# A change to a kernel

A Trainium2 kernel in Tile for eight cores. Each change is traced through the code before it is run; then its result is given, and at the end why.

## The inputs

From the reference program:

~~~python
D_MODEL = 1024
BATCH = 1
SEQ = 2048
DEPTH = 1
LRU_HEADS = 16
LRU_HEAD_DIM = 64
D_LRU = LRU_HEADS * LRU_HEAD_DIM
SC_GROUPS = 8
SC_GROUP_DIM = 64
D_SC = SC_GROUPS * SC_GROUP_DIM
D_MIX = D_LRU + D_SC
D_IN = 2 * D_LRU + 3 * D_SC
LRU_CONV_WIDTH = 4
SC_CONV_WIDTH = 3
RG_C = 8.0
D_FF = 3 * D_MODEL
FFN_CONV_WIDTH = 3
EPS = 1e-6
kernel_name = "hymba_style_rglru_shortconv_convffn"
_drawn_inputs = setup_float32
def setup_float32(seed: int = 0) -> dict:
    key = jax.random.key(0)
    ks = jax.random.split(key, 20)
    f32 = jnp.float32
    res_scale = (2.0 * DEPTH) ** -0.5
    x = jax.random.normal(ks[0], (BATCH, SEQ, D_MODEL), f32)
    norm1_g = 1.0 + 0.02 * jax.random.normal(ks[1], (DEPTH, D_MODEL), f32)
    w_in = jax.random.normal(ks[2], (DEPTH, D_MODEL, D_IN), f32) * D_MODEL ** -0.5
    lru_conv_w = jax.random.normal(ks[3], (DEPTH, LRU_CONV_WIDTH, D_LRU), f32) * LRU_CONV_WIDTH ** -0.5
    lru_conv_b = 0.02 * jax.random.normal(ks[4], (DEPTH, D_LRU), f32)
    lru_wa = jax.random.normal(ks[5], (DEPTH, LRU_HEADS, LRU_HEAD_DIM, LRU_HEAD_DIM), f32) * LRU_HEAD_DIM ** -0.5
    lru_ba = 0.02 * jax.random.normal(ks[6], (DEPTH, D_LRU), f32)
    lru_wx = jax.random.normal(ks[7], (DEPTH, LRU_HEADS, LRU_HEAD_DIM, LRU_HEAD_DIM), f32) * LRU_HEAD_DIM ** -0.5
    lru_bx = 0.02 * jax.random.normal(ks[8], (DEPTH, D_LRU), f32)
    u = jax.random.uniform(ks[9], (DEPTH, D_LRU), f32, minval=0.9, maxval=0.999)
    a0 = u ** (1.0 / RG_C)
    lru_lambda = jnp.log(a0) - jnp.log1p(-a0)
    sc_conv_w = jax.random.normal(ks[10], (DEPTH, SC_CONV_WIDTH, D_SC), f32) * SC_CONV_WIDTH ** -0.5
    w_out = jax.random.normal(ks[11], (DEPTH, D_MIX, D_MODEL), f32) * D_MIX ** -0.5 * res_scale
    norm2_g = 1.0 + 0.02 * jax.random.normal(ks[12], (DEPTH, D_MODEL), f32)
    w_up = jax.random.normal(ks[13], (DEPTH, D_MODEL, 2 * D_FF), f32) * D_MODEL ** -0.5
    ffn_conv_w = jax.random.normal(ks[14], (DEPTH, FFN_CONV_WIDTH, 2 * D_FF), f32) * FFN_CONV_WIDTH ** -0.5
    w_down = jax.random.normal(ks[15], (DEPTH, D_FF, D_MODEL), f32) * D_FF ** -0.5 * res_scale
    final_g = 1.0 + 0.02 * jax.random.normal(ks[16], (D_MODEL,), f32)
    return {"x": x, "norm1_g": norm1_g, "w_in": w_in, "lru_conv_w": lru_conv_w,
            "lru_conv_b": lru_conv_b, "lru_wa": lru_wa, "lru_ba": lru_ba, "lru_wx": lru_wx,
            "lru_bx": lru_bx, "lru_lambda": lru_lambda, "sc_conv_w": sc_conv_w, "w_out": w_out,
            "norm2_g": norm2_g, "w_up": w_up, "ffn_conv_w": ffn_conv_w, "w_down": w_down,
            "final_g": final_g}
def setup_float32(seed=0):
    import zlib
    import numpy as np
    out = dict(_drawn_inputs(seed))
    spreads = {}
    factors = {'norm1_g': 3.493,
     'lru_ba': 55.859,
     'lru_bx': 57.883,
     'norm2_g': 17.363,
     'final_g': 8.176,
     'lru_conv_b': 5.713}
    for name, (base, spread) in spreads.items():
        noise = np.random.default_rng([zlib.crc32(name.encode()), seed]).standard_normal(out[name].shape)
        drawn = base * np.exp(spread * noise) if base else spread * noise
        out[name] = __import__('jax').numpy.asarray(drawn.astype(out[name].dtype))
    for name, factor in factors.items():
        out[name] = (out[name] * factor).astype(out[name].dtype)
    return out
def setup_inputs():
    return {k: jnp.asarray(v).astype(jnp.bfloat16) for k, v in setup_float32(0).items()}
~~~

## The kernel

This version passes the check below.

~~~python
import numpy as np
from contextlib import ExitStack
import concourse.bass as bass
from concourse import mybir
from concourse.masks import make_identity
from concourse.libnrt import PhysicalAddress
from concourse.replica_groups import get_dma_mask_from_physical, logical_to_physical_core_id
BF = mybir.dt.bfloat16
F32 = mybir.dt.float32
ACTF = mybir.ActivationFunctionType
OP = mybir.AluOpType
EPS = 1e-6
NB = 10
NW = 9
GS = 4
WS = 0
def input_shard_spec():
    return {}
def kernel(tc, ins, outs):
    nc = tc.nc
    out = outs[0]
    x = ins["x"]
    groups = [list(range(8))]
    V, S, G, T = nc.vector, nc.scalar, nc.gpsimd, nc.tensor
    mask_np = np.ones((8, 128), np.float32)
    mask_np[0] = 0.0
    mask_dram = nc.inline_tensor(mask_np, name="mask_tab")
    with tc.sbuf_pool(name="const", bufs=1) as cp, \
         tc.sbuf_pool(name="ring", bufs=NB) as ring, \
         tc.sbuf_pool(name="act", bufs=1) as ap_, \
         tc.psum_pool(name="ps", bufs=8) as pp:
        def ps(shape, dt=F32):
            return pp.tile(shape, dt, tag="ps", name="ps")
        eng = mybir.EngineType
        ms = ExitStack()
        ms.enter_context(tc.manual_schedule(engines={eng.PE, eng.Activation, eng.DVE, eng.Pool, eng.SP}))
        epst = cp.tile([128, 1], F32, name="epst")
        V.memset(epst[:], EPS)
        ss1 = cp.tile([128, 3, 2], F32, name="ss1")
        V.memset(ss1[:], 0.5)
        mhalf = cp.tile([128, 1], F32, name="mhalf")
        V.memset(mhalf[:], -0.5)
        warm = cp.tile([128, 1], F32, name="warm")
        S.activation(out=warm[:], in_=epst[:], func=ACTF.Softplus)
        p_sp = nc.sync.partition_id()
        p_act = nc.scalar.partition_id()
        p_dve = nc.vector.partition_id()
        x0 = cp.tile([128, 1024], BF, name="x0")
        x1t = cp.tile([128, 1024], BF, name="x1t")
        xh = cp.tile([6, 1024], BF, name="xh")
        nc.sync.dma_start(out=x0[:], in_=x[0, bass.ds(p_sp * 256, 128), :])
        S.dma_start(out=x1t[:], in_=x[0, bass.ds(p_act * 256 + 128, 128), :])
        nc.sync.dma_start(out=xh[:], in_=x[0, bass.ds(((p_sp + 7) % 8) * 256 + 250, 6), :])
        def rows(a):
            return a.flatten().rearrange("(r q) -> r q", q=128)
        junkw = cp.tile([128, 512], BF, name="junkw")
        V.memset(junkw[:], 0.0)
        ones = cp.tile([128, 128], BF, name="ones")
        V.memset(ones[:], 1.0)
        WG = cp.tile([128, 2, 8, 128], BF, name="WG")
        V.memset(WG[:], 0.0)
        P0 = cp.tile([16, 128], BF, name="P0")
        P1 = cp.tile([56, 128], BF, name="P1")
        P2 = cp.tile([100, 128], BF, name="P2")
        P3 = cp.tile([72, 128], BF, name="P3")
        ident = cp.tile([128, 128], BF, name="ident")
        identf = cp.tile([128, 128], F32, name="identf")
        maskt = cp.tile([128, 1], F32, name="maskt")
        make_identity(nc, ident[:])
        G.dma_start(out=P0[0:8, :], in_=rows(ins["norm1_g"][:, :]))
        G.dma_start(out=P0[8:16, :], in_=rows(ins["lru_lambda"][:, :]))
        every = ap_.tile([16, 8, 128], F32, name="every")
        stT = ap_.tile([16, 128], F32, name="stT")
        xst = ExitStack()
        xcc = xst.enter_context(tc.collective(replica_groups=groups, shared_outs=[every[:]], sems=1))
        G.dma_start(out=P1[0:32, :], in_=rows(ins["lru_conv_w"][0, :, :]))
        S.dma_start(out=maskt[:], in_=mask_dram[bass.ds(p_act, 1), :].rearrange("a p -> p a"))
        S.dma_start(out=P1[32:40, :], in_=rows(ins["lru_conv_b"][:, :]))
        S.dma_start(out=P1[40:48, :], in_=rows(ins["lru_ba"][:, :]))
        G.dma_start(out=P1[48:56, :], in_=rows(ins["lru_bx"][:, :]))
        make_identity(nc, identf[:])
        wup_ps = ps([128, 512])
        g1 = cp.tile([128, 16], F32, name="g1")
        tpg = ps([128, 1024], BF)
        for i in range(NW):
            if i == NW - 2:
                T.transpose(out=tpg[:, 0:16], in_=P0[:], identity=ident[0:16, 0:16])
            T.matmul(out=wup_ps[:], lhsT=ones[:], rhs=junkw[:], start=True, stop=True)
        def load_gates():
            for gi, nme in enumerate(["lru_wa", "lru_wx"]):
                wv = ins[nme][0].rearrange("(c t) i j -> t i c j", t=2)
                for t2 in range(2):
                    nc.sync.dma_start(out=WG[64 * t2:64 * t2 + 64, gi, :, 64 * t2:64 * t2 + 64], in_=wv[t2])
        fw = rows(ins["ffn_conv_w"][0, :, :])
        def chunk_in(w, c0, parts=1):
            t = ring.tile([128, 8, 512], BF, tag="w", name="w")
            src = w[0].rearrange("(k p) n -> p k n", p=128)[:, :, c0:c0 + 512]
            kk = 8 // parts
            for i in range(parts):
                nc.sync.dma_start(out=t[:, i * kk:(i + 1) * kk, :], in_=src[:, i * kk:(i + 1) * kk, :])
            return t
        def chunk_row(w, r0):
            t = ring.tile([128, 4, 1024], BF, tag="w", name="w")
            src = w[0][r0:r0 + 512, :].rearrange("(k p) n -> p k n", p=128)
            nc.sync.dma_start(out=t[:], in_=src)
            return t
        win = {}
        for n, c0 in enumerate([0, 512, 2560, 3072, 2048, 1024, 1536]):
            win[c0] = chunk_in(ins["w_in"], c0, parts=4 if n == 0 else 1)
            if n == 0:
                load_gates()
            if n == 1:
                nc.sync.dma_start(out=P2[0:12, :], in_=rows(ins["sc_conv_w"][0, :, :]))
                nc.sync.dma_start(out=P2[12:20, :], in_=rows(ins["norm2_g"][:, :]))
            if n == 2:
                nc.sync.dma_start(out=P2[20:92, :], in_=fw[0:72, :])
                nc.sync.dma_start(out=P3[:], in_=fw[72:144, :])
                nc.sync.dma_start(out=P2[92:100, :], in_=rows(ins["final_g"][:].unsqueeze(0)))
        wout = {c: chunk_row(ins["w_out"], c * 512) for c in (2, 0)}
        wup = {}
        wdn = []
        def load_up():
            wout[1] = chunk_row(ins["w_out"], 512)
            for c in range(6):
                wup[c] = chunk_in(ins["w_up"], c * 512)
                wup[c + 6] = chunk_in(ins["w_up"], 3072 + c * 512)
            wdn.extend(chunk_row(ins["w_down"], c * 512) for c in range(6))
        hT = ap_.tile([128, 8, 262], BF, name="hT")
        with tc.sbuf_pool(name="nrm", bufs=1) as np_:
            junk = np_.tile([128, 1024], BF, name="junk")
            junk2 = np_.tile([128, 1024], BF, name="junk2")
            rs1 = cp.tile([128, 3], F32, name="rs1")
            ssum = cp.tile([128, 3], F32, name="ssum")
            sp = cp.tile([128, 8], F32, name="sp")
            ch = cp.tile([128, 1, 8], F32, name="ch")
            xns = [np_.tile([128, 1024], BF, name="xn0"), np_.tile([128, 1024], BF, name="xn1"),
                   np_.tile([6, 1024], BF, name="xnh")]
            for c, (xx, P_) in enumerate([(x0, 128), (x1t, 128), (xh, 6)]):
                S.activation(out=junk[0:P_, 0:512], in_=xx[0:P_, 0:512], func=ACTF.Square, accum_out=ss1[0:P_, c, 0:1])
                V.scalar_tensor_tensor(out=junk2[0:P_, 0:512], in0=xx[0:P_, 512:1024], scalar=1.0, in1=xx[0:P_, 512:1024],
                                       op0=OP.mult, op1=OP.mult, accum_out=ss1[0:P_, c, 1:2])
                V.scalar_tensor_tensor(out=ssum[:, c:c + 1], in0=ss1[:, c, 0:1], scalar=1024 * EPS, in1=ss1[:, c, 1:2],
                                       op0=OP.add, op1=OP.add)
                G.tensor_tensor(out=rs1[:, c:c + 1], in0=ssum[:, c:c + 1], in1=mhalf[:], op=OP.pow)
                if c == 1:
                    V.tensor_scalar(out=g1[:], in0=tpg[:, 0:16], scalar1=32.0, scalar2=None, op0=OP.mult)
            S.activation(out=sp[:], in_=g1[:, 8:16], func=ACTF.Softplus, scale=-1.0 / 32)
            S.activation(out=warm[:], in_=sp[:, 0:1], func=ACTF.Exp)
            V.tensor_scalar(out=xns[0][:], in0=x0[:], scalar1=rs1[:, 0:1], scalar2=None, op0=OP.mult)
            V.tensor_scalar(out=xns[1][:], in0=x1t[:], scalar1=rs1[:, 1:2], scalar2=None, op0=OP.mult)
            V.tensor_scalar(out=xns[2][:], in0=xh[:], scalar1=rs1[0:6, 2:3], scalar2=maskt[0:6, :], op0=OP.mult, op1=OP.mult)
            V.tensor_scalar(out=ch[:, 0, :], in0=sp[:], scalar1=-4.0, scalar2=None, op0=OP.mult)
            tps = [ps([128, 2, 512], BF) for _ in range(4)]
            for c, (q0, q1) in enumerate([(6, 134), (134, 262), (0, 6)]):
                for d in range(8):
                    P_ = q1 - q0
                    T.transpose(out=tps[d // 2][:, d % 2, q0:q1], in_=xns[c][:, d * 128:(d + 1) * 128],
                                identity=ident[0:P_, 0:P_])
            for d in range(8):
                src = tps[d // 2][:, d % 2, 0:262]
                if d // 2 % 2 == 0:
                    S.activation(out=hT[:, d, :], in_=src, func=ACTF.Copy, scale=g1[:, d:d + 1])
                else:
                    V.tensor_scalar(out=hT[:, d, :], in0=src, scalar1=g1[:, d:d + 1], scalar2=None, op0=OP.mult)
        par = cp.tile([128, 56], F32, name="par")
        tp = ps([128, 1024], BF)
        T.transpose(out=tp[:, 0:56], in_=P1[:], identity=ident[0:56, 0:56])
        V.tensor_copy(par[:], tp[:, 0:56])
        def lw(i, ct): return par[:, i * 8 + ct:i * 8 + ct + 1]
        def lb(ct): return par[:, 32 + ct:33 + ct]
        par2 = cp.tile([128, 172], F32, name="par2")
        def sw(i, ct): return par2[:, i * 4 + ct:1 + i * 4 + ct]
        def g2(d): return par2[:, 12 + d:13 + d]
        def fwc(i, ft):
            q = 20 + i * 48 + ft
            q += 8 if q >= 92 else 0
            return par2[:, q:q + 1]
        hb = cp.tile([128, 16], F32, name="hb")
        V.tensor_scalar(out=hb[:], in0=par[:, 40:56], scalar1=0.5, scalar2=None, op0=OP.mult)
        def zmm(col, q0):
            w = win[(col // 512) * 512]
            cc = col % 512
            pt = ps([128, 512])
            n = 262 - q0
            for i, k in enumerate((2, 0, 3, 1, 6, 7, 4, 5)):
                T.matmul(out=pt[:, 0:n], lhsT=w[:, k, cc:cc + 128], rhs=hT[:, k, q0:262], start=(i == 0), stop=(i == 7))
            return pt
        y = ap_.tile([128, 12, 258], BF, name="y")
        xb1 = ap_.tile([128, 8, 258], BF, name="xb1")
        with tc.sbuf_pool(name="lru", bufs=1, reuse_waits="tile") as lp, \
                tc.sbuf_pool(name="lru2", bufs=3, reuse_waits="tile") as lp2:
            xc = lp.tile([128, 8, 258], BF, name="xc")
            av = lp.tile([128, 8, 258], F32, name="av")
            th = lp.tile([128, 8, 258], F32, name="th")
            bv = lp.tile([128, 8, 258], BF, name="bv")
            gel = lp.tile([128, 8, 258], BF, name="gel")
            sr = lp.tile([128, 8], F32, name="sr")
            st = lp.tile([128, 16], F32, name="st")
            trh = lp.tile([128, 8, 258], F32, name="trh")
            csb = lp.tile([128, 4, 260], BF, name="csb")
            tt_ = lp.tile([128, 4, 260], BF, name="tt_")
            bsb = lp.tile([128, 4, 258], BF, name="bsb")
            zp, rp, ip, tr, ti, la = {}, {}, {}, {}, {}, {}
            pq = []
            def pool_fill(n):
                for _ in range(min(n, len(pq))):
                    pq.pop(0)()
            def conv(ct, fill=()):
                fill = list(fill) + [lambda: None] * 2
                t0 = lp2.tile([128, 258], F32, name="t0")
                z = zp.pop(ct)
                S.activation(out=t0[:], in_=z[:, 3:261], func=ACTF.Identity, scale=lw(3, ct), bias=lb(ct))
                t1 = lp2.tile([128, 258], F32, name="t1")
                V.scalar_tensor_tensor(out=t1[:], in0=z[:, 2:260], scalar=lw(2, ct), in1=t0[:], op0=OP.mult, op1=OP.add)
                fill[0]()
                t2 = lp2.tile([128, 258], F32, name="t2")
                V.scalar_tensor_tensor(out=t2[:], in0=z[:, 1:259], scalar=lw(1, ct), in1=t1[:], op0=OP.mult, op1=OP.add)
                fill[1]()
                V.scalar_tensor_tensor(out=xc[:, ct, :], in0=z[:, 0:258], scalar=lw(0, ct), in1=t2[:], op0=OP.mult, op1=OP.add)
            def gates(ct):
                rp[ct] = ps([128, 512])
                T.matmul(out=rp[ct][:, 0:258], lhsT=WG[:, 0, ct, :], rhs=xc[:, ct, :], start=True, stop=True)
                ip[ct] = ps([128, 512])
                T.matmul(out=ip[ct][:, 0:258], lhsT=WG[:, 1, ct, :], rhs=xc[:, ct, :], start=True, stop=True)
                S.activation(out=trh[:, ct, :], in_=rp.pop(ct)[:, 0:258], func=ACTF.Tanh, scale=0.5, bias=hb[:, ct:ct + 1],
                             accum_out=sr[:, ct:ct + 1])
                ti[ct] = lp2.tile([128, 258], BF, name="ti")
                S.activation(out=ti[ct][:], in_=ip.pop(ct)[:, 0:258], func=ACTF.Tanh, scale=0.5, bias=hb[:, 8 + ct:9 + ct])
                la[ct] = lp2.tile([128, 258], F32, name="la")
                G.tensor_scalar(out=la[ct][:], in0=trh[:, ct, :], scalar1=1.0, scalar2=ch[:, 0, ct:ct + 1], op0=OP.add, op1=OP.mult)
                pool_fill(2)
            def decay(ct):
                S.activation(out=av[:, ct, :], in_=la[ct][:], func=ACTF.Exp)
                S.activation(out=th[:, ct, :], in_=la.pop(ct)[:], func=ACTF.Tanh, scale=-0.5)
            def drive_a(ct):
                V.scalar_tensor_tensor(out=bv[:, ct, :], in0=ti.pop(ct)[:], scalar=1.0, in1=xc[:, ct, :], op0=OP.add, op1=OP.mult)
            def drive_b(ct):
                V.scalar_tensor_tensor(out=bv[:, ct, :], in0=av[:, ct, :], scalar=1.0, in1=bv[:, ct, :], op0=OP.add, op1=OP.mult)
            cps, xps, bps, c0s = {}, {}, {}, {}
            def sc_mm(ct, which):
                if which == 0:
                    cps[ct] = zmm(2560 + ct * 128, 2)
                elif which == 1:
                    xps[ct] = zmm(3072 + ct * 128, 2)
                else:
                    bps[ct] = zmm(2048 + ct * 128, 4)
            def sc_c(ct):
                S.activation(out=csb[:, ct, :], in_=cps.pop(ct)[:, 0:260], func=ACTF.Copy)
            def sc_x(ct):
                V.tensor_tensor(out=tt_[:, ct, :], in0=xps.pop(ct)[:, 0:260], in1=csb[:, ct, :], op=OP.mult)
            def sc_conv(ct):
                c0 = lp.tile([128, 258], F32, name=f"c0_{ct}")
                c1 = lp2.tile([128, 258], F32, name="c1")
                c0s[ct] = c0
                pq.extend([
                    lambda: G.tensor_scalar(out=c0[:], in0=tt_[:, ct, 0:258], scalar1=sw(0, ct), scalar2=0.0, op0=OP.mult, op1=OP.add),
                    lambda: G.tensor_scalar(out=c1[:], in0=tt_[:, ct, 1:259], scalar1=sw(1, ct), scalar2=0.0, op0=OP.mult, op1=OP.add),
                    lambda: G.tensor_add(c0[:], c0[:], c1[:]),
                    lambda: G.tensor_scalar(out=c1[:], in0=tt_[:, ct, 2:260], scalar1=sw(2, ct), scalar2=0.0, op0=OP.mult, op1=OP.add),
                    lambda: G.tensor_add(c0[:], c0[:], c1[:]),
                ])
            def sc_y(ct):
                G.tensor_tensor(out=y[:, 8 + ct, :], in0=bsb[:, ct, :], in1=c0s.pop(ct)[:], op=OP.mult)
            def sc_b(ct):
                S.activation(out=bsb[:, ct, :], in_=bps.pop(ct)[:, 0:258], func=ACTF.Copy)
            for i in range(8):
                if i == 5:
                    tpp = ps([128, 1024], BF)
                    T.transpose(out=tpp[:, 0:100], in_=P2[:], identity=ident[0:100, 0:100])
                    T.transpose(out=tpp[:, 100:172], in_=P3[:], identity=ident[0:72, 0:72])
                    V.tensor_copy(par2[:], tpp[:, 0:172])
                zp[i] = zmm(i * 128, 1)
                conv(i, [lambda: drive_a(i - 3), lambda: drive_b(i - 3)] if i >= 3 else ())
                if i >= 2:
                    gates(i - 2)
                if i >= 2:
                    decay(i - 2)
                if i >= 4:
                    sc_mm(i - 4, 0)
                    sc_c(i - 4)
                if i >= 6:
                    sc_mm(i - 6, 1)
                    sc_x(i - 6)
                    sc_conv(i - 6)
            gates(6)
            decay(6)
            gates(7)
            decay(7)
            drive_a(5)
            s1 = lp.tile([128, 8], F32, name="s1")
            V.tensor_add(s1[:], trh[:, :, 256], trh[:, :, 257])
            drive_a(6)
            V.scalar_tensor_tensor(out=s1[:], in0=sr[:], scalar=256.0, in1=s1[:], op0=OP.add, op1=OP.subtract)
            drive_b(5)
            drive_a(7)
            V.tensor_tensor(out=s1[:], in0=s1[:], in1=ch[:, 0, :], op=OP.mult)
            drive_b(6)
            drive_b(7)
            for ct in (2, 3):
                sc_mm(ct, 1)
                sc_x(ct)
                sc_conv(ct)
            S.activation(out=st[:, 0:8], in_=s1[:], func=ACTF.Exp)
            thb = lp.tile([128, 8, 258], BF, name="thb")
            for c0, c1 in ((0, 2), (2, 5), (5, 8)):
                S.activation(out=thb[:, c0:c1, :], in_=th[:, c0:c1, :], func=ACTF.Sqrt, scale=0.25)
            S.activation(out=warm[:], in_=th[:, 7, 0:1], func=ACTF.Gelu_apprx_tanh)
            for ct in range(4):
                sc_mm(ct, 2)
                sc_b(ct)
            pool_fill(99)
            for ct in range(4):
                sc_y(ct)
            def drive_c(ct):
                V.tensor_tensor(out=bv[:, ct, :], in0=bv[:, ct, :], in1=thb[:, ct, :], op=OP.mult)
            def scan1(ct):
                V.tensor_tensor_scan(out=trh[:, ct, 0:256], data0=av[:, ct, 0:256], data1=bv[:, ct, 0:256], initial=0.0,
                                     op0=OP.mult, op1=OP.add)
            V.tensor_scalar(out=bv[:, :, 0:2], in0=bv[:, :, 0:2], scalar1=maskt[:], scalar2=None, op0=OP.mult)
            drive_c(0)
            for ct in range(8):
                if ct < 7:
                    drive_c(ct + 1)
                scan1(ct)
            V.tensor_copy(st[:, 8:16].unsqueeze(2), trh[:, :, 255:256])
            def gate(ct):
                gp = zmm(1024 + ct * 128, 4)
                S.activation(out=gel[:, ct, :], in_=gp[:, 0:258], func=ACTF.Gelu_apprx_tanh)
            for ct in range(GS):
                gate(ct)
            stp = ps([128, 512])
            T.transpose(out=stp[0:16, 0:128], in_=st[:], identity=identf[:])
            V.tensor_copy(stT[:], stp[0:16, 0:128])
            (recv,) = xcc.sems
            inc = xcc.remote_dma_broadcast_einops(every[:], stT[:], remote_sem=recv, repeat="R p f -> S p R f")
            xcc.wait_inc(recv, inc, acquire=[every[:]])
            xst.close()
            gatet = lp.tile([16, 1], F32, name="gatet")
            nc.sync.dma_start(out=gatet[:], in_=every[:, 0, 0:1])
            load_up()
            for ct in range(GS, 8):
                gate(ct)
            wps = [ps([128, 512]) for _ in range(7)]
            def wsc(ks, ds_):
                for k in ks:
                    for d in ds_:
                        T.matmul(out=wps[d][:, 0:258], lhsT=wout[2][:, k, d * 128:(d + 1) * 128], rhs=y[:, 8 + k, :],
                                 start=(k == 0), stop=False)
            wsc(range(WS), range(7))
            evp = ps([128, 512])
            for r in range(8):
                T.transpose(out=evp[:, r * 16:r * 16 + 16], in_=every[:, r, :], identity=identf[0:16, 0:16])
            AA = lp.tile([128, 8, 9], F32, name="AA")
            HH = lp.tile([128, 8, 9], F32, name="HH")
            V.memset(AA[:], 0.0)
            V.memset(HH[:], 0.0)
            ev = evp[:, 0:128].rearrange("p (r s c) -> p s c r", r=8, s=2)
            V.tensor_copy(AA[:, :, 1:9], ev[:, 0])
            V.tensor_copy(HH[:, :, 1:9], ev[:, 1])
            CC = lp.tile([128, 72], F32, name="CC")
            V.tensor_tensor_scan(out=CC[:], data0=AA[:].rearrange("p a b -> p (a b)"),
                                 data1=HH[:].rearrange("p a b -> p (a b)"), initial=0.0, op0=OP.mult, op1=OP.add)
            car = lp.tile([128, 8], F32, name="car")
            V.tensor_copy(car[:].unsqueeze(2), CC[:].rearrange("p (a b) -> p a b", b=9)[:, :, bass.ds(p_dve, 1)])
            wsc(range(WS, 4), range(7))
            wps.append(ps([128, 512]))
            wsc(range(4), [7])
            for d in range(8):
                dd = slice(d * 128, (d + 1) * 128)
                T.matmul(out=wps[d][:, 0:2], lhsT=xh[:, dd], rhs=ident[0:6, 4:6], start=False, stop=False)
                T.matmul(out=wps[d][:, 2:130], lhsT=x0[:, dd], rhs=ident[:], start=False, stop=False)
                T.matmul(out=wps[d][:, 130:258], lhsT=x1t[:, dd], rhs=ident[:], start=False, stop=False)
            for ct in range(8):
                hs = lp2.tile([128, 258], BF, name="hs")
                V.tensor_tensor_scan(out=hs[:], data0=av[:, ct, :], data1=bv[:, ct, :], initial=car[:, ct:ct + 1],
                                     op0=OP.mult, op1=OP.add)
                V.tensor_tensor(out=y[:, ct, :], in0=hs[:], in1=gel[:, ct, :], op=OP.mult)
            for k in range(6):
                for d in range(8):
                    T.matmul(out=wps[d][:, 0:258], lhsT=wout[k // 4][:, k % 4, d * 128:(d + 1) * 128], rhs=y[:, k, :],
                             start=False, stop=False)
            for d in range(8):
                for k in (6, 7):
                    T.matmul(out=wps[d][:, 0:258], lhsT=wout[1][:, k % 4, d * 128:(d + 1) * 128], rhs=y[:, k, :],
                             start=False, stop=(k == 7))
            x1g = ap_.tile([128, 8, 258], BF, name="x1g")
            sq = ap_.tile([128, 8, 258], BF, name="sq")
            S.activation(out=warm[:], in_=epst[:], func=ACTF.Abs_reciprocal_sqrt)
            for d in range(8):
                S.activation(out=x1g[:, d, :], in_=wps[d][:, 0:258], func=ACTF.Copy, scale=g2(d))
                V.tensor_copy(xb1[:, d, :], wps[d][:, 0:258])
                if d % 2 == 0:
                    G.tensor_tensor(out=sq[:, d, :], in0=xb1[:, d, :], in1=xb1[:, d, :], op=OP.mult)
                else:
                    V.tensor_tensor(out=sq[:, d, :], in0=xb1[:, d, :], in1=xb1[:, d, :], op=OP.mult)
        ms.close()
        ssp = ps([128, 512])
        for d in range(8):
            T.matmul(out=ssp[:, 0:258], lhsT=ones[:], rhs=sq[:, d, :], start=(d == 0), stop=(d == 7))
        rs2 = ap_.tile([128, 258], F32, name="rs2")
        S.activation(out=rs2[:], in_=ssp[:, 0:258], func=ACTF.Abs_reciprocal_sqrt, scale=1.0 / 1024, bias=epst[:])
        V.tensor_scalar(out=rs2[:, 0:2], in0=rs2[:, 0:2], scalar1=maskt[:], scalar2=None, op0=OP.mult)
        h2 = ap_.tile([128, 8, 258], BF, name="h2")
        for d in range(8):
            V.tensor_tensor(out=h2[:, d, :], in0=x1g[:, d, :], in1=rs2[:], op=OP.mult)
        with tc.sbuf_pool(name="ffn", bufs=3, reuse_waits="tile") as fp, tc.sbuf_pool(name="fin", bufs=1, reuse_waits="tile") as fin:
            gT = fin.tile([128, 24, 256], BF, name="gT")
            def upmm(col, src):
                w = wup[col // 512]
                cc_ = col % 512
                pt = ps([128, 512])
                for k in range(8):
                    T.matmul(out=pt[:, 0:258], lhsT=w[:, k, cc_:cc_ + 128], rhs=src[:, k, :], start=(k == 0), stop=(k == 7))
                return pt
            for f in range(24):
                raw = f < 2
                us = [upmm(hf * 3072 + f * 128, x1g if raw else h2) for hf in range(2)]
                if raw:
                    for hf in range(2):
                        sc_ = fp.tile([128, 258], F32, name="us")
                        V.tensor_tensor(out=sc_[:], in0=us[hf][:, 0:258], in1=rs2[:], op=OP.mult)
                        us[hf] = sc_
                a0, a1, res = [], [], []
                for hf in range(2):
                    a0.append(fp.tile([128, 256], F32, name=f"a0_{hf}"))
                    S.activation(out=a0[hf][:], in_=us[hf][:, 2:258], func=ACTF.Copy, scale=fwc(2, hf * 24 + f))
                for hf in range(2):
                    a1.append(fp.tile([128, 256], F32, name=f"a1_{hf}"))
                    V.scalar_tensor_tensor(out=a1[hf][:], in0=us[hf][:, 1:257], scalar=fwc(1, hf * 24 + f), in1=a0[hf][:],
                                           op0=OP.mult, op1=OP.add)
                for hf in range(2):
                    res.append(fp.tile([128, 256], BF, name=f"a2_{hf}"))
                    V.scalar_tensor_tensor(out=res[hf][:], in0=us[hf][:, 0:256], scalar=fwc(0, hf * 24 + f), in1=a1[hf][:],
                                           op0=OP.mult, op1=OP.add)
                gg = fp.tile([128, 256], BF, name="gg")
                S.activation(out=gg[:], in_=res[0][:], func=ACTF.Gelu_apprx_tanh)
                G.tensor_tensor(out=gT[:, f, :], in0=gg[:], in1=res[1][:], op=OP.mult)
            dfg = fin.tile([128, 8, 128], BF, name="dfg")
            for d in range(8):
                G.tensor_scalar(out=dfg[:, d, :], in0=ident[:], scalar1=par2[:, 92 + d:93 + d], scalar2=0.0,
                                op0=OP.mult, op1=OP.add)
            S.activation(out=warm[:], in_=epst[:], func=ACTF.Abs_reciprocal_sqrt)
            pieces = [(0, 128, 4), (128, 80, 5), (208, 48, 6)]
            NP = len(pieces)
            evs = []
            for p, (_, n, _) in enumerate(pieces):
                if p < 2:
                    evs.append([ring.tile([128, 4, 1024], BF, tag="w", name="w") for _ in range(2)])
                else:
                    evs.append([fin.tile([n, 3, 1024], BF, name=f"evn{p}"), fin.tile([n, 4, 1024], BF, name=f"evf{p}")])
            ev_aps = [e[:] for pair in evs for e in pair]
            ms.enter_context(tc.manual_schedule(engines={eng.PE, eng.Activation, eng.DVE, eng.Pool, eng.SP}))
            with tc.collective(replica_groups=groups, shared_outs=ev_aps, sems=2 * NP) as cc:
                pend = []
                def flush(k=None):
                    for _ in range(len(pend) if k is None else min(k, len(pend))):
                        pend.pop(0)()
                def down(acc, f, ds_, d0, t0, n, start, stop):
                    for j, d in enumerate(ds_):
                        T.matmul(out=acc[:, (d - d0) * n:(d - d0 + 1) * n],
                                 lhsT=wdn[f // 4][:, f % 4, d * 128:(d + 1) * 128], rhs=gT[:, f, t0:t0 + n],
                                 start=start and j == 0, stop=stop and j == len(ds_) - 1)
                def finish_group(p, acc, d0, d1, st_):
                    t0, n, _ = pieces[p]
                    g = d1 - d0
                    x2, sq3, fps, ssq = st_
                    V.tensor_tensor(out=x2[:, d0:d1, :], in0=acc[:, 0:g * n].rearrange("p (a b) -> p a b", b=n),
                                    in1=xb1[:, d0:d1, 2 + t0:2 + t0 + n], op=OP.add)
                    S.activation(out=sq3[:, d0:d1, :], in_=x2[:, d0:d1, :], func=ACTF.Square)
                    def mm():
                        for d in range(d0, d1):
                            T.matmul(out=fps[d // 4][0:n, (d % 4) * 128:(d % 4 + 1) * 128], lhsT=x2[:, d, :], rhs=dfg[:, d, :],
                                     start=True, stop=True)
                        for d in range(d0, d1):
                            T.matmul(out=ssq[0:n, 0:1], lhsT=sq3[:, d, :], rhs=ones[:, 0:1], start=(d == 0), stop=(d == 7))
                    pend.append(mm)
                def finish_piece(p, st_):
                    t0, n, _ = pieces[p]
                    x2, sq3, fps, ssq = st_
                    def fin_():
                        rs = fin.tile([n, 1], F32, name=f"rs3_{p}")
                        S.activation(out=rs[:], in_=ssq[0:n, 0:1], func=ACTF.Abs_reciprocal_sqrt, scale=1.0 / 1024,
                                     bias=epst[0:n, :])
                        fo = fin.tile([n, 1024], BF, name=f"fo{p}")
                        S.activation(out=fo[:, 0:512], in_=fps[0][0:n, :], func=ACTF.Copy, scale=rs[:])
                        V.tensor_scalar(out=fo[:, 512:1024], in0=fps[1][0:n, :], scalar1=rs[:], scalar2=None, op0=OP.mult)
                        send(p, fo)
                    pend.append(fin_)
                def send(p, fo):
                    t0, n, _ = pieces[p]
                    ev = [evs[p][0][0:n, 0:3, :], evs[p][1][0:n, 0:4, :]]
                    dst = out[0].rearrange("(r t) f -> t r f", r=8)[t0:t0 + n]
                    for arm in tc.SwitchCoreId([eng.Pool], n=128):
                        r = arm.logical % 8
                        tgt = logical_to_physical_core_id(arm.logical - r, arm.node_id_4)
                        pa = PhysicalAddress.from_phys(tgt)
                        if r == 0:
                            for h, qs in enumerate((range(1, 4), range(4, 8))):
                                total = 0
                                for q in qs:
                                    src = logical_to_physical_core_id(arm.logical + q, arm.node_id_4)
                                    total += get_dma_mask_from_physical(src, tgt).bit_count()
                                cc.wait_inc(cc.sems[2 * p + h], total, acquire=[ev[h]])
                        else:
                            cc.remote_dma(ev[r // 4][:, (r - 1) % 4 if r < 4 else r - 4, :], fo[:], remote_sem=cc.sems[2 * p + r // 4], pid=pa.pnc,
                                          routing_id=pa.rid, dma_engine_mask=get_dma_mask_from_physical(arm.pa.phys, tgt))
                    nc.sync.dma_start(out=dst[:, 0, :], in_=fo[:], cond=(p_sp == 0))
                    nc.sync.dma_start(out=dst[:, 1:4, :], in_=ev[0], cond=(p_sp == 0))
                    nc.sync.dma_start(out=dst[:, 4:8, :], in_=ev[1], cond=(p_sp == 0))
                cc.wait_entry_barrier(synchronizes=ev_aps)
                for p, (t0, n, da) in enumerate(pieces):
                    accs = [ps([128, 512]) for _ in range(2)]
                    st_ = (fin.tile([128, 8, n], BF, name=f"x2_{p}"), fin.tile([128, 8, n], BF, name=f"sq3_{p}"),
                           [ps([128, 512]) for _ in range(2)], ps([128, 512]))
                    grp = [(0, da), (da, 8)]
                    if p == 0:
                        for f in range(24):
                            for a in range(2):
                                down(accs[a], f, range(*grp[a]), grp[a][0], t0, n, f == 0, f == 23)
                        for a in range(2):
                            finish_group(p, accs[a], *grp[a], st_)
                    else:
                        for a in range(2):
                            for f in range(24):
                                down(accs[a], f, range(*grp[a]), grp[a][0], t0, n, f == 0, f == 23)
                                if f in (12, 16, 20):
                                    flush(1)
                            finish_group(p, accs[a], *grp[a], st_)
                    finish_piece(p, st_)
                flush()
            ms.close()
~~~

## The check

Each version is built for the chip and then run in the instruction-level simulator with its race detector on. The run must end, and the outputs must be finite and agree with the reference within bounds. A version can fail by a data race, a semaphore race, a deadlock, NaN or inf, wrong values, a read of memory that it has not written, or a refusal by the build. The simulator fills memory that was never written with NaN and refuses most reads of bytes that still belong to an earlier tile. Tile gives a tile its slot at its first write; tiles of one tag take their slots in the order in which the code first writes them, while other ready work may be reordered; a deadlock over slots is found when the kernel is built.

## Change 1, to the kernel above

~~~diff
--- before.py
+++ after.py
@@ -12,8 +12,9 @@
 EPS = 1e-6
 NB = 10
 NW = 9
-GS = 4
-WS = 0
+GS = 7
+WS = 2
+NR = 4
 def input_shard_spec():
     return {}
 def kernel(tc, ins, outs):
@@ -36,10 +37,8 @@
         ms.enter_context(tc.manual_schedule(engines={eng.PE, eng.Activation, eng.DVE, eng.Pool, eng.SP}))
         epst = cp.tile([128, 1], F32, name="epst")
         V.memset(epst[:], EPS)
-        ss1 = cp.tile([128, 3, 2], F32, name="ss1")
+        ss1 = cp.tile([128, 3], F32, name="ss1")
         V.memset(ss1[:], 0.5)
-        mhalf = cp.tile([128, 1], F32, name="mhalf")
-        V.memset(mhalf[:], -0.5)
         warm = cp.tile([128, 1], F32, name="warm")
         S.activation(out=warm[:], in_=epst[:], func=ACTF.Softplus)
         p_sp = nc.sync.partition_id()
@@ -57,6 +56,8 @@
         V.memset(junkw[:], 0.0)
         ones = cp.tile([128, 128], BF, name="ones")
         V.memset(ones[:], 1.0)
+        onesf = cp.tile([128, 128], F32, name="onesf")
+        V.memset(onesf[:], 1.0)
         WG = cp.tile([128, 2, 8, 128], BF, name="WG")
         V.memset(WG[:], 0.0)
         P0 = cp.tile([16, 128], BF, name="P0")
@@ -75,8 +76,8 @@
         xcc = xst.enter_context(tc.collective(replica_groups=groups, shared_outs=[every[:]], sems=1))
         G.dma_start(out=P1[0:32, :], in_=rows(ins["lru_conv_w"][0, :, :]))
         S.dma_start(out=maskt[:], in_=mask_dram[bass.ds(p_act, 1), :].rearrange("a p -> p a"))
-        S.dma_start(out=P1[32:40, :], in_=rows(ins["lru_conv_b"][:, :]))
-        S.dma_start(out=P1[40:48, :], in_=rows(ins["lru_ba"][:, :]))
+        G.dma_start(out=P1[32:40, :], in_=rows(ins["lru_conv_b"][:, :]))
+        G.dma_start(out=P1[40:48, :], in_=rows(ins["lru_ba"][:, :]))
         G.dma_start(out=P1[48:56, :], in_=rows(ins["lru_bx"][:, :]))
         make_identity(nc, identf[:])
         wup_ps = ps([128, 512])
@@ -92,12 +93,14 @@
                 for t2 in range(2):
                     nc.sync.dma_start(out=WG[64 * t2:64 * t2 + 64, gi, :, 64 * t2:64 * t2 + 64], in_=wv[t2])
         fw = rows(ins["ffn_conv_w"][0, :, :])
-        def chunk_in(w, c0, parts=1):
+        def chunk_in(w, c0, parts=1, between=None):
             t = ring.tile([128, 8, 512], BF, tag="w", name="w")
             src = w[0].rearrange("(k p) n -> p k n", p=128)[:, :, c0:c0 + 512]
-            kk = 8 // parts
+            kk = 512 // parts
             for i in range(parts):
-                nc.sync.dma_start(out=t[:, i * kk:(i + 1) * kk, :], in_=src[:, i * kk:(i + 1) * kk, :])
+                nc.sync.dma_start(out=t[:, :, i * kk:(i + 1) * kk], in_=src[:, :, i * kk:(i + 1) * kk])
+                if i == 0 and between:
+                    between()
             return t
         def chunk_row(w, r0):
             t = ring.tile([128, 4, 1024], BF, tag="w", name="w")
@@ -105,10 +108,8 @@
             nc.sync.dma_start(out=t[:], in_=src)
             return t
         win = {}
-        for n, c0 in enumerate([0, 512, 2560, 3072, 2048, 1024, 1536]):
-            win[c0] = chunk_in(ins["w_in"], c0, parts=4 if n == 0 else 1)
-            if n == 0:
-                load_gates()
+        for n, c0 in enumerate([0, 2560, 512, 3072, 2048, 1024, 1536]):
+            win[c0] = chunk_in(ins["w_in"], c0, parts=2 if n < 3 else 1, between=load_gates if n == 0 else None)
             if n == 1:
                 nc.sync.dma_start(out=P2[0:12, :], in_=rows(ins["sc_conv_w"][0, :, :]))
                 nc.sync.dma_start(out=P2[12:20, :], in_=rows(ins["norm2_g"][:, :]))
@@ -126,46 +127,50 @@
                 wup[c + 6] = chunk_in(ins["w_up"], 3072 + c * 512)
             wdn.extend(chunk_row(ins["w_down"], c * 512) for c in range(6))
         hT = ap_.tile([128, 8, 262], BF, name="hT")
-        with tc.sbuf_pool(name="nrm", bufs=1) as np_:
-            junk = np_.tile([128, 1024], BF, name="junk")
-            junk2 = np_.tile([128, 1024], BF, name="junk2")
-            rs1 = cp.tile([128, 3], F32, name="rs1")
-            ssum = cp.tile([128, 3], F32, name="ssum")
-            sp = cp.tile([128, 8], F32, name="sp")
-            ch = cp.tile([128, 1, 8], F32, name="ch")
-            xns = [np_.tile([128, 1024], BF, name="xn0"), np_.tile([128, 1024], BF, name="xn1"),
-                   np_.tile([6, 1024], BF, name="xnh")]
-            for c, (xx, P_) in enumerate([(x0, 128), (x1t, 128), (xh, 6)]):
-                S.activation(out=junk[0:P_, 0:512], in_=xx[0:P_, 0:512], func=ACTF.Square, accum_out=ss1[0:P_, c, 0:1])
-                V.scalar_tensor_tensor(out=junk2[0:P_, 0:512], in0=xx[0:P_, 512:1024], scalar=1.0, in1=xx[0:P_, 512:1024],
-                                       op0=OP.mult, op1=OP.mult, accum_out=ss1[0:P_, c, 1:2])
-                V.scalar_tensor_tensor(out=ssum[:, c:c + 1], in0=ss1[:, c, 0:1], scalar=1024 * EPS, in1=ss1[:, c, 1:2],
-                                       op0=OP.add, op1=OP.add)
-                G.tensor_tensor(out=rs1[:, c:c + 1], in0=ssum[:, c:c + 1], in1=mhalf[:], op=OP.pow)
-                if c == 1:
-                    V.tensor_scalar(out=g1[:], in0=tpg[:, 0:16], scalar1=32.0, scalar2=None, op0=OP.mult)
-            S.activation(out=sp[:], in_=g1[:, 8:16], func=ACTF.Softplus, scale=-1.0 / 32)
-            S.activation(out=warm[:], in_=sp[:, 0:1], func=ACTF.Exp)
-            V.tensor_scalar(out=xns[0][:], in0=x0[:], scalar1=rs1[:, 0:1], scalar2=None, op0=OP.mult)
-            V.tensor_scalar(out=xns[1][:], in0=x1t[:], scalar1=rs1[:, 1:2], scalar2=None, op0=OP.mult)
-            V.tensor_scalar(out=xns[2][:], in0=xh[:], scalar1=rs1[0:6, 2:3], scalar2=maskt[0:6, :], op0=OP.mult, op1=OP.mult)
-            V.tensor_scalar(out=ch[:, 0, :], in0=sp[:], scalar1=-4.0, scalar2=None, op0=OP.mult)
-            tps = [ps([128, 2, 512], BF) for _ in range(4)]
-            for c, (q0, q1) in enumerate([(6, 134), (134, 262), (0, 6)]):
-                for d in range(8):
-                    P_ = q1 - q0
-                    T.transpose(out=tps[d // 2][:, d % 2, q0:q1], in_=xns[c][:, d * 128:(d + 1) * 128],
-                                identity=ident[0:P_, 0:P_])
+        xT = ap_.tile([128, 8, 262], BF, name="xT")
+        hg = ap_.tile([128, 8, 262], BF, name="hg")
+        rs1 = cp.tile([128, 3], F32, name="rs1")
+        sp = cp.tile([128, 8], F32, name="sp")
+        ch = cp.tile([128, 1, 8], F32, name="ch")
+        junkq = cp.tile([128, 128], F32, name="junkq")
+        dg = cp.tile([128, 262], F32, name="dg")
+        rsb = cp.tile([128, 262], F32, name="rsb")
+        blocks = [(x0, 128, 6), (x1t, 128, 134), (xh, 6, 0)]
+        xps_ = []
+        for c, (xx, P_, q0) in enumerate(blocks):
+            xp = ps([128, 8, P_], BF)
+            xps_.append(xp)
             for d in range(8):
-                src = tps[d // 2][:, d % 2, 0:262]
-                if d // 2 % 2 == 0:
-                    S.activation(out=hT[:, d, :], in_=src, func=ACTF.Copy, scale=g1[:, d:d + 1])
-                else:
-                    V.tensor_scalar(out=hT[:, d, :], in0=src, scalar1=g1[:, d:d + 1], scalar2=None, op0=OP.mult)
+                T.transpose(out=xp[:, d, :], in_=xx[:, d * 128:(d + 1) * 128], identity=ident[0:P_, 0:P_])
+        V.tensor_copy(g1[:], tpg[:, 0:16])
+        S.activation(out=sp[:], in_=g1[:, 8:16], func=ACTF.Softplus, scale=-1.0)
+        for c in range(2):
+            q0 = blocks[c][2]
+            S.activation(out=xT[:, 0:4, q0:q0 + 128], in_=xps_[c][:, 0:4, :], func=ACTF.Copy)
+            V.tensor_copy(xT[:, 4:8, q0:q0 + 128], xps_[c][:, 4:8, :])
+        V.tensor_copy(xT[:, :, 0:6], xps_[2][:])
+        S.activation(out=warm[:], in_=epst[:], func=ACTF.Tanh)
+        def hgate(d):
+            V.tensor_scalar(out=hg[:, d, :], in0=xT[:, d, :], scalar1=g1[:, d:d + 1], scalar2=None, op0=OP.mult)
+        gram = ps([128, 512])
+        for c, (xx, P_, q0) in enumerate(blocks):
+            for d in range(8):
+                T.matmul(out=gram[0:P_, c * 128:c * 128 + P_], lhsT=xT[:, d, q0:q0 + P_], rhs=xT[:, d, q0:q0 + P_],
+                         start=(d == 0), stop=(d == 7))
+        for d in range(4):
+            hgate(d)
+        for c, (xx, P_, q0) in enumerate(blocks):
+            V.scalar_tensor_tensor(out=junkq[0:P_, 0:P_], in0=gram[0:P_, c * 128:c * 128 + P_], scalar=1.0 / 1024,
+                                   in1=ident[0:P_, 0:P_], op0=OP.mult, op1=OP.mult, accum_out=ss1[0:P_, c:c + 1])
+        G.tensor_scalar(out=rs1[:], in0=ss1[:], scalar1=EPS, scalar2=-0.5, op0=OP.add, op1=OP.pow)
+        for d in range(4, 8):
+            hgate(d)
+        V.tensor_scalar(out=dg[:, 6:134], in0=identf[:], scalar1=rs1[:, 0:1], scalar2=None, op0=OP.mult)
+        V.tensor_scalar(out=dg[:, 134:262], in0=identf[:], scalar1=rs1[:, 1:2], scalar2=None, op0=OP.mult)
+        V.tensor_scalar(out=dg[0:6, 0:6], in0=identf[0:6, 0:6], scalar1=rs1[0:6, 2:3], scalar2=maskt[0:6, :], op0=OP.mult,
+                        op1=OP.mult)
+        V.tensor_scalar(out=ch[:, 0, :], in0=sp[:], scalar1=-4.0, scalar2=None, op0=OP.mult)
         par = cp.tile([128, 56], F32, name="par")
-        tp = ps([128, 1024], BF)
-        T.transpose(out=tp[:, 0:56], in_=P1[:], identity=ident[0:56, 0:56])
-        V.tensor_copy(par[:], tp[:, 0:56])
         def lw(i, ct): return par[:, i * 8 + ct:i * 8 + ct + 1]
         def lb(ct): return par[:, 32 + ct:33 + ct]
         par2 = cp.tile([128, 172], F32, name="par2")
@@ -176,14 +181,14 @@
             q += 8 if q >= 92 else 0
             return par2[:, q:q + 1]
         hb = cp.tile([128, 16], F32, name="hb")
-        V.tensor_scalar(out=hb[:], in0=par[:, 40:56], scalar1=0.5, scalar2=None, op0=OP.mult)
-        def zmm(col, q0):
+        def zmm(col, q0, h=None):
+            h = hT if h is None else h
             w = win[(col // 512) * 512]
             cc = col % 512
             pt = ps([128, 512])
             n = 262 - q0
-            for i, k in enumerate((2, 0, 3, 1, 6, 7, 4, 5)):
-                T.matmul(out=pt[:, 0:n], lhsT=w[:, k, cc:cc + 128], rhs=hT[:, k, q0:262], start=(i == 0), stop=(i == 7))
+            for i, k in enumerate((0, 1, 2, 3, 4, 5, 6, 7)):
+                T.matmul(out=pt[:, 0:n], lhsT=w[:, k, cc:cc + 128], rhs=h[:, k, q0:262], start=(i == 0), stop=(i == 7))
             return pt
         y = ap_.tile([128, 12, 258], BF, name="y")
         xb1 = ap_.tile([128, 8, 258], BF, name="xb1")
@@ -209,6 +214,10 @@
                 fill = list(fill) + [lambda: None] * 2
                 t0 = lp2.tile([128, 258], F32, name="t0")
                 z = zp.pop(ct)
+                if ct < NR:
+                    zs = lp2.tile([128, 261], F32, name="zs")
+                    V.tensor_tensor(out=zs[:], in0=z[:, 0:261], in1=rsb[:, 1:262], op=OP.mult)
+                    z = zs
                 S.activation(out=t0[:], in_=z[:, 3:261], func=ACTF.Identity, scale=lw(3, ct), bias=lb(ct))
                 t1 = lp2.tile([128, 258], F32, name="t1")
                 V.scalar_tensor_tensor(out=t1[:], in0=z[:, 2:260], scalar=lw(2, ct), in1=t0[:], op0=OP.mult, op1=OP.add)
@@ -263,27 +272,69 @@
                 G.tensor_tensor(out=y[:, 8 + ct, :], in0=bsb[:, ct, :], in1=c0s.pop(ct)[:], op=OP.mult)
             def sc_b(ct):
                 S.activation(out=bsb[:, ct, :], in_=bps.pop(ct)[:, 0:258], func=ACTF.Copy)
-            for i in range(8):
-                if i == 5:
-                    tpp = ps([128, 1024], BF)
-                    T.transpose(out=tpp[:, 0:100], in_=P2[:], identity=ident[0:100, 0:100])
-                    T.transpose(out=tpp[:, 100:172], in_=P3[:], identity=ident[0:72, 0:72])
-                    V.tensor_copy(par2[:], tpp[:, 0:172])
-                zp[i] = zmm(i * 128, 1)
-                conv(i, [lambda: drive_a(i - 3), lambda: drive_b(i - 3)] if i >= 3 else ())
-                if i >= 2:
-                    gates(i - 2)
-                if i >= 2:
-                    decay(i - 2)
-                if i >= 4:
-                    sc_mm(i - 4, 0)
-                    sc_c(i - 4)
-                if i >= 6:
-                    sc_mm(i - 6, 1)
-                    sc_x(i - 6)
-                    sc_conv(i - 6)
+            def hnorm(d):
+                e = G if d in (2, 4, 6) else V
+                e.tensor_tensor(out=hT[:, d, :], in0=hg[:, d, :], in1=rsb[:], op=OP.mult)
+            def zl(i):
+                zp[i] = zmm(i * 128, 1, hg if i < NR else None)
+            zl(0)
+            tp = ps([128, 1024], BF)
+            T.transpose(out=tp[:, 0:56], in_=P1[:], identity=ident[0:56, 0:56])
+            rsp = ps([128, 512])
+            T.matmul(out=rsp[:, 0:6], lhsT=onesf[0:6, :], rhs=dg[0:6, 0:6], start=True, stop=True)
+            T.matmul(out=rsp[:, 6:262], lhsT=onesf[:], rhs=dg[:, 6:262], start=True, stop=True)
+            S.activation(out=rsb[:], in_=rsp[:, 0:262], func=ACTF.Copy)
+            V.tensor_copy(par[:], tp[:, 0:56])
+            V.tensor_scalar(out=hb[:], in0=par[:, 40:56], scalar1=0.5, scalar2=None, op0=OP.mult)
+            for d in (2, 4, 6):
+                hnorm(d)
+            zl(1)
+            zl(2)
+            conv(0, [lambda: hnorm(0), lambda: hnorm(1)])
+            zl(3)
+            conv(1, [lambda: hnorm(3), lambda: (hnorm(5), hnorm(7))])
+            gates(0)
+            decay(0)
+            sc_mm(0, 0)
+            conv(2)
+            gates(1)
+            sc_c(0)
+            decay(1)
+            sc_mm(1, 0)
+            sc_mm(2, 0)
+            conv(3, [lambda: drive_a(0), lambda: drive_b(0)])
+            gates(2)
+            sc_c(1)
+            decay(2)
+            sc_mm(3, 0)
+            zl(4)
+            tpp = ps([128, 1024], BF)
+            T.transpose(out=tpp[:, 0:100], in_=P2[:], identity=ident[0:100, 0:100])
+            T.transpose(out=tpp[:, 100:172], in_=P3[:], identity=ident[0:72, 0:72])
+            V.tensor_copy(par2[:], tpp[:, 0:172])
+            conv(4, [lambda: drive_a(1), lambda: drive_b(1)])
+            gates(3)
+            sc_c(2)
+            decay(3)
+            zl(5)
+            conv(5, [lambda: drive_a(2), lambda: drive_b(2)])
+            gates(4)
+            sc_c(3)
+            decay(4)
+            sc_mm(0, 1)
+            sc_x(0)
+            sc_conv(0)
+            zl(6)
+            conv(6, [lambda: drive_a(3), lambda: drive_b(3)])
+            gates(5)
+            decay(5)
+            zl(7)
+            conv(7, [lambda: drive_a(4), lambda: drive_b(4)])
             gates(6)
             decay(6)
+            sc_mm(1, 1)
+            sc_x(1)
+            sc_conv(1)
             gates(7)
             decay(7)
             drive_a(5)
@@ -365,11 +416,6 @@
             wsc(range(WS, 4), range(7))
             wps.append(ps([128, 512]))
             wsc(range(4), [7])
-            for d in range(8):
-                dd = slice(d * 128, (d + 1) * 128)
-                T.matmul(out=wps[d][:, 0:2], lhsT=xh[:, dd], rhs=ident[0:6, 4:6], start=False, stop=False)
-                T.matmul(out=wps[d][:, 2:130], lhsT=x0[:, dd], rhs=ident[:], start=False, stop=False)
-                T.matmul(out=wps[d][:, 130:258], lhsT=x1t[:, dd], rhs=ident[:], start=False, stop=False)
             for ct in range(8):
                 hs = lp2.tile([128, 258], BF, name="hs")
                 V.tensor_tensor_scan(out=hs[:], data0=av[:, ct, :], data1=bv[:, ct, :], initial=car[:, ct:ct + 1],
@@ -387,8 +433,8 @@
             sq = ap_.tile([128, 8, 258], BF, name="sq")
             S.activation(out=warm[:], in_=epst[:], func=ACTF.Abs_reciprocal_sqrt)
             for d in range(8):
-                S.activation(out=x1g[:, d, :], in_=wps[d][:, 0:258], func=ACTF.Copy, scale=g2(d))
-                V.tensor_copy(xb1[:, d, :], wps[d][:, 0:258])
+                V.tensor_tensor(out=xb1[:, d, :], in0=wps[d][:, 0:258], in1=xT[:, d, 4:262], op=OP.add)
+                S.activation(out=x1g[:, d, :], in_=xb1[:, d, :], func=ACTF.Copy, scale=g2(d))
                 if d % 2 == 0:
                     G.tensor_tensor(out=sq[:, d, :], in0=xb1[:, d, :], in1=xb1[:, d, :], op=OP.mult)
                 else:
~~~

### Trace

1. The hunks in order.
 - Constants: `GS` 4→7, `WS` 0→2, new `NR = 4`.
 - `ss1` becomes [128,3]; `mhalf` goes; `onesf` F32 arrives.
 - Two `P1` loads move to the Pool queue.
 - `chunk_in` splits columns instead of k and takes `between`; the `win` order changes.
 - The norm block goes (pool `nrm`, `xns`, `tps`). New: `xT`, `hg`, `junkq`, `dg`, `rsb`, three `xp` banks, bank `gram`.
 - `zmm` takes `h`; `conv` gains `zs`; the main loop is unrolled with `hnorm`, `zl`, bank `rsp`.
 - The residual matmuls into `wps` go; `xb1` adds `xT`, and `x1g` reads `xb1`.

2. `chunk_in`: with parts=2, kk=256, so i=0 covers columns 0:256 and i=1 covers 256:512. With parts=1, kk=512. Each covers the tile exactly. `load_gates` still runs after `V.memset(WG[:], 0.0)` is traced. The seven keys 0, 2560, 512, 3072, 2048, 1024, 1536 are all still loaded. The coverage is complete.

3. Transposes: `xp = ps([128, 8, P_], BF)` takes 8·128·2 = 2048 B, exactly one bank. For `xh` each run is 6 bf16 = 12 B, starting at d·12: even length, 4-byte aligned. The Trainium skill on PSUM says narrow transposes write aligned pairs, which both shapes satisfy. ACT and DVE both read `xps_[c]`, in one bank. Can they collide? Same-bank accesses of two engines within one tile are serialized by dependency tracking, so the reads do not overlap.

4. `xT` columns: 0:6 from block 2, 6:134 from block 0, 134:262 from block 1, all eight d. All 262 columns are written before `gram`, `hgate` or the residual reads them.

5. `gram`: groups at columns 0:128, 128:256, 256:262, each with start at d=0 and stop at d=7. Does the second start destroy the first? A start clears bits, not data, and group c is finished before c+1 begins. The diagonal of `xT.T @ xT` is the row's sum of squares; `scalar=1.0 / 1024` and the mask by `ident` leave the mean in `ss1`. For c=2 only rows 0:6 are written; the memset to 0.5 covers the rest, so `rs1` is finite everywhere. The add/pow on Pool reads SBUF only and gives (mean+EPS)^-0.5.

6. `dg`: columns 6:134 and 134:262 on 128 rows, 0:6 on rows 0:6. The short matmul uses `dg[0:6, 0:6]`, the long one `dg[:, 6:262]`; the unwritten corner is never read. Both write disjoint columns of `rsp`, with start each, so 0:262 is filled. Summing the diagonal over partitions broadcasts rs to every partition; `maskt` zeroes core 0's halo. `rsb` is therefore the intended factor.

7. Scale: formerly sums without 1/1024 were balanced by g1·32. Now the mean is used and `g1` is unscaled; Softplus changes from -1/32 to -1.0 to match. The two constants agree.

8. `hg` and `hT`: `zl(i)` for i<4 reads `hg` (all eight `hgate` calls traced earlier) from column 1. `zs` multiplies z[:,0:261] by `rsb[:, 1:262]`: column j of z is absolute column j+1, correct. `hnorm` covers 2, 4, 6 on Pool, 0 and 1 in conv(0), 3, 5 and 7 in conv(1). The first reader of `hT` is `sc_mm(0, 0)`, after conv(1). Every block is written first.

9. PSUM slots, eight. `wup_ps`, `tpg`, three `xp`, `gram`, z0, `tp` fill them. `rsp` takes the slot of `wup_ps`, whose last matmul is earlier; z1 takes `tpg`'s, z2 and z3 take `xp` ones. gates(0) takes the third `xp` and `gram`. `sc_mm(0, 0)` takes the slot of `tp` or `rsp`, both read before `zs` of conv(0). Middle: gates(1) reuses the other of `tp` and `rsp`, and z0; c1 reuses z1, and c2 finds a released bank, with conv(2) already traced. Later: zl(5) comes after `sc_c(2)`, and `sc_mm(0, 1)` after `sc_c(3)`, so each finds a released bank. Every release precedes its taker in code order, so no cycle forms.

10. `lru2` slots, three per tag. `ti[3]` in gates(3) needs `ti[0]` gone: drive_a(0) is in conv(3), earlier. `ti[7]` needs `ti[4]`: drive_a(4) is in conv(7), before gates(7). drive_b(4) in conv(7) reads `av` from decay(4), earlier. `par` and `hb` are written before conv(0); `par2` before `sc_conv(0)` queues any use of `sw`.

11. `GS`=7, `WS`=2: gates 0..6 run before `stp`, gate 7 after. win[1536] is held until gate(7), which needs nothing from the load queue behind it, so the ring advances. `wsc(range(0,2))` starts seven banks and `evp` is the eighth; the remaining k=2,3 continue with start False. The eighth `wps` waits for `evp`'s reads, which precede it. `y[:, 8:10]` is written by `sc_y` earlier.

12. Residual: `xb1 = wps + xT[:, d, 4:262]`, 258 columns, halo columns 4:6 first, as the removed `ident[0:6, 4:6]` selected. One PSUM input, one SBUF, so VectorE accepts it. `wps` still gets stop at k=7. `x1g` from bf16 `xb1` adds one rounding.

13. Space, bytes per partition, padded to 32. const about 17728, ring 81920, act 40960 (with `rs2` 1056 and `h2` 4128), lru 52800, lru2 3·7424 = 22272. The total is 215680 against about 212,800, over by about 2,800. Do all live together? `rs2` and `h2` are first written after the lru pools close, and a tile gets its slot at first write. Without them the peak is 210496, which fits by about 2,300. In the ffn phase: 17728+81920+40960+43104+20064 = 203776, which fits. The close depends on the pool `act` not reserving later tags in advance.

14. No ordering or value fault survives. The riskiest new access is the first `hT` read in `sc_mm(0, 0)`, closed by the `hnorm` fills in conv(1). The remaining doubt is the tight SBUF total, which a refusal by the build would expose first. The forecast is a pass.

Verdict before the run: it passes the check (chance of passing: 71 in 100).

### Result

The version was refused by the build.

~~~text
AssertionError: tensor_scalar on nc.gpsimd: op0=add and op1=pow must each be one of bypass, add, subtract, mult, max, min, is_equal, is_gt, is_ge, is_le, is_lt, the Pool engine's TENSOR_SCALAR op set (neuron-cc: NCC_IXCG966 "Instruction engine check failed (Pool)"; a bit-vector op pair is a Vector-engine-only form there, NCC_IBIR766). not_equal and the bit-vector ops run on nc.vector.tensor_scalar; divide, pow, mod and abs_max on neither engine's tensor_scalar
~~~

## Trying a fix

The build refuses a `tensor_scalar` on `nc.gpsimd` whose pair is op0=add, op1=pow: the Pool set it lists holds add but not pow. One line brings this pair: `G.tensor_scalar(out=rs1[:], in0=ss1[:], scalar1=EPS, scalar2=-0.5, op0=OP.add, op1=OP.pow)`, added by change 1. Step 5 checked only the memory and the arithmetic. The passing kernel raised to -0.5 with `G.tensor_tensor(..., in1=mhalf[:], op=OP.pow)`, another instruction form; the change deleted `mhalf`. The message also rules out pow in the Vector engine's tensor_scalar, so moving the line there is no cure. A repair has to supply (mean + EPS)^-0.5 for the three columns of `rs1`: add EPS on VectorE, then take the power by `tensor_tensor` against a [128, 3] tile of -0.5. The other printed Pool `tensor_scalar` calls use only add and mult.

~~~diff
--- before.py
+++ after.py
@@ -40,4 +40,6 @@
         ss1 = cp.tile([128, 3], F32, name="ss1")
         V.memset(ss1[:], 0.5)
+        mhalf = cp.tile([128, 3], F32, name="mhalf")
+        V.memset(mhalf[:], -0.5)
         warm = cp.tile([128, 1], F32, name="warm")
         S.activation(out=warm[:], in_=epst[:], func=ACTF.Softplus)
@@ -163,5 +165,6 @@
             V.scalar_tensor_tensor(out=junkq[0:P_, 0:P_], in0=gram[0:P_, c * 128:c * 128 + P_], scalar=1.0 / 1024,
                                    in1=ident[0:P_, 0:P_], op0=OP.mult, op1=OP.mult, accum_out=ss1[0:P_, c:c + 1])
-        G.tensor_scalar(out=rs1[:], in0=ss1[:], scalar1=EPS, scalar2=-0.5, op0=OP.add, op1=OP.pow)
+        V.tensor_scalar(out=ss1[:], in0=ss1[:], scalar1=EPS, scalar2=None, op0=OP.add)
+        G.tensor_tensor(out=rs1[:], in0=ss1[:], in1=mhalf[:], op=OP.pow)
         for d in range(4, 8):
             hgate(d)
~~~

The Pool power now has the form that the passing kernel built, with equal [128, 3] float32 shapes, and every element of `ss1` is written and positive. `mhalf` adds 32 bytes per partition, so the peak without `rs2` and `h2` is 210528 against about 212,800. If the pool `act` reserves those two from the start, the total is 215712 and the build refuses it. That space question, hidden until now, is the main risk; the slot order looks sound. Chance of passing: 70 in 100.

The patched version was refused by the build.

~~~text
ValueError: Not enough space for pool "lru2" with 21.75 kb per partition, max_allocated=0 in MemoryType.SB. There was 18.9375 kb per partition left
Pool allocated at kernel.py:199
~~~

### A second try, on top of the first

The first fault is gone: the Pool op check no longer stops the build, and a space fault that it hid now shows. Pool `lru2` asks for 21.75 kb, the 22272 bytes of step 13, and 18.9375 kb (19392) is left, so 2880 bytes are missing. The size of the shortage fits pool `act` taking room for all its tiles, `rs2` and `h2` included, which step 13 left out of the peak. Change 1 set this off by adding `xT`, `hg`, `onesf`, `junkq`, `dg`, `rsb` and three `zs` slots. A repair has to free 2880 bytes while the lru pools are open. `h2` is 8 x 258 bf16, 4128 bytes, and is used only after they close, so it can move to pool `fin`; the new tiles of the change all stay.

~~~diff
--- before.py
+++ after.py
@@ -450,8 +450,8 @@
         S.activation(out=rs2[:], in_=ssp[:, 0:258], func=ACTF.Abs_reciprocal_sqrt, scale=1.0 / 1024, bias=epst[:])
         V.tensor_scalar(out=rs2[:, 0:2], in0=rs2[:, 0:2], scalar1=maskt[:], scalar2=None, op0=OP.mult)
-        h2 = ap_.tile([128, 8, 258], BF, name="h2")
-        for d in range(8):
-            V.tensor_tensor(out=h2[:, d, :], in0=x1g[:, d, :], in1=rs2[:], op=OP.mult)
         with tc.sbuf_pool(name="ffn", bufs=3, reuse_waits="tile") as fp, tc.sbuf_pool(name="fin", bufs=1, reuse_waits="tile") as fin:
+            h2 = fin.tile([128, 8, 258], BF, name="h2")
+            for d in range(8):
+                V.tensor_tensor(out=h2[:, d, :], in0=x1g[:, d, :], in1=rs2[:], op=OP.mult)
             gT = fin.tile([128, 24, 256], BF, name="gT")
             def upmm(col, src):
~~~

With `h2` out of `act`, 19392 + 4128 = 23520 bytes face the 22272 of `lru2`, leaving 1248. In the last phase the move adds nothing to the total, about 204 thousand of about 212,800 bytes. `h2` may now lie over bytes of the lru pools, so its writes may wait for their readers, none of which needs `h2`. Slot order or values in the unrolled loop, not yet run, remain the risk. Chance of passing: 77 in 100.

The patched version passed the check.

The run confirms that the two patches together build and pass; the patched version was not run on a chip. They cure both faults. Moving `h2` gives up only its own bytes in `act`: its writes may now wait for the last readers of lru tiles beneath it. `act` reserving late tags is inferred, not shown.

## Why change 1 failed

An op is allowed per instruction form and engine, as the build's own op list shows. The two-operand power against the constant tile `mhalf` protected the old line, because that form builds on Pool.

The second fault follows the space rule: the pools open together must fit the partition. The runs bear out counting a pool's late tiles from the start, since taking `h2` out of `act` was enough. Before the change, fewer tiles were held while the lru pools were open, and that left room for them.

On a chip. The build refuses this version, so no program exists and nothing reaches a chip.

The trace in hindsight. Step 5 went wrong. It wrote "The add/pow on Pool reads SBUF only and gives (mean+EPS)^-0.5", testing the operand's memory but not whether the instruction takes that op. The clue was printed: the passing code kept a whole tile `mhalf` of -0.5 and a `tensor_tensor` just to supply a constant exponent. The immediate was a new form for `pow`, with no accepted example in the kernel. The printed code could raise the doubt but not decide it.

Step 13 went wrong too. It had found 215680 against about 212,800, then took `rs2` and `h2` out of the peak because they are written late, while conceding that this depends on pool `act` not reserving later tags. The first try added 32 bytes for `mhalf` and was short by 2880, so the change's own layout was already short by 2848. The total that step 13 computed first was the one to trust.

To carry over. When a change fuses a Pool `tensor_tensor` and its constant tile into a `tensor_scalar` with an immediate, check that each op is allowed in that instruction form on that engine; an op accepted in one form, here `pow`, can be refused in another. When a space total fits only if the late tiles of a pool that is already open are left out, count them in and treat the result as a refusal.
